# A change to a kernel

A Trainium2 kernel in raw Bass. Each change is traced through the code before it is run; then its result is given, and at the end why.

## The inputs

From the reference program:

~~~python
D_MODEL = 1024
BATCH = 1
SEQ = 512
DEPTH = 1
D_CONV = D_MODEL // 2
CONV_WIDTH = 31
M_INNER = D_MODEL // 2
M_HEADS = 4
M_HEAD_DIM = M_INNER // M_HEADS
QK_CONV_WIDTH = 4
CHUNK = 64
N_GROUPS = 4
E_PER_GROUP = 8
N_EXPERTS = N_GROUPS * E_PER_GROUP
TOP_K = 2
D_EXPERT = D_MODEL // 2
EXPERT_ROWS = 128
RMS_EPS = 1e-6
LN_EPS = 1e-5
IN_WIDTHS = (D_CONV, D_CONV, M_INNER, M_INNER, M_INNER, M_INNER, M_HEADS, M_HEADS, D_MODEL, D_MODEL)
D_IN = 2 * D_CONV + 4 * M_INNER + 2 * M_HEADS + 2 * D_MODEL
DEPTH_2 = 2
N_A_LAYERS = DEPTH_2 // 2
N_B_LAYERS = DEPTH_2 - N_A_LAYERS
A_HEADS = 8
A_DK = 128
A_DV = 128
A_CONV = 4
A_CHUNK = 64
A_QK = A_HEADS * A_DK
A_V = A_HEADS * A_DV
A_IN = 2 * A_QK + 2 * A_V + 2 * A_HEADS
B_HEADS = 16
B_KV_HEADS = 4
B_GROUP = B_HEADS // B_KV_HEADS
B_DH = 64
B_WINDOW = 128
B_BLOCK = 128
FFN_DIM = 2816
FFN_CONV = 3
EPS = 1e-6
_drawn_inputs = setup_inputs
def setup_inputs(seed=0):
    out = dict(first_inputs(seed))
    for name, value in second_inputs(seed + 1).items():
        if name != "x":
            out[name + "_2"] = value
    return out
def setup_inputs(seed=0):
    import zlib
    import numpy as np
    out = dict(_drawn_inputs(seed))
    spreads = {}
    factors = {'g_norm1': 6.671,
     'conv_dw_b': 5.256,
     'conv_ln_g': 8.0,
     'conv_ln_b': 6.669,
     'qk_conv_b': 7.338,
     'm_norm_g': 8.0,
     'g_norm2': 3.239,
     'b_rg': 8.0,
     'b_re': 8.0,
     'kv_norm_2': 3.631,
     'kv_b_2': 3.668,
     'b_norm_2': 6.147,
     'b_b_q_2': 8.0,
     'b_b_o_2': 9.834,
     'f_conv_b_2': 2.992,
     'b_sinks_2': 7.7}
    for name, (base, spread) in spreads.items():
        noise = np.random.default_rng([zlib.crc32(name.encode()), seed]).standard_normal(out[name].shape)
        drawn = base * np.exp(spread * noise) if base else spread * noise
        out[name] = __import__('jax').numpy.asarray(drawn.astype(out[name].dtype))
    for name, factor in factors.items():
        out[name] = (out[name] * factor).astype(out[name].dtype)
    return out
~~~

## The kernel

This version passes the check below. Parts that the changes do not touch are left out, as marked.

~~~python
from contextlib import ExitStack
import numpy as np
import concourse.bass as bass
from concourse import mybir
ALU = mybir.AluOpType
ACT = mybir.ActivationFunctionType
AX = mybir.AxisListType.X
F32 = mybir.dt.float32
F32R = mybir.dt.float32r
I32 = mybir.dt.int32
P = 128
D = 1024
# ... lines 13 to 55 left out
CONSTS = [("ident", P), ("ones", P), ("after", P), ("tri_strict", P), ("tri_incl", P),
# ... lines 57 to 105 left out
def build(nc, xt_in, wada, wall, wexp, w_if, w_router, w_ab, vecs, rows, b_if, cst_in, ints, att_bias, out_t):
# ... lines 107 to 110 left out
    with ctx:
        def sb(name, shape, dt=F32):
            return ctx.enter_context(nc.sbuf_tensor(name, shape, dt))
# ... lines 114 to 118 left out
        PS = ctx.enter_context(nc.psum_tensor("PS", [P, 8, 512], F32))
# ... lines 120 to 154 left out
        ident, ones = C("ident"), C("ones")
# ... lines 156 to 164 left out
        both = sb("both", [P, NG + E])
# ... lines 166 to 185 left out
        rs = [carve(NT) for _ in range(14)]
        r4 = [carve(NT, NG) for _ in range(3)]
        r8 = [carve(NT, EPG) for _ in range(5)]
        asg = [carve(NT, E) for _ in range(6)]
        onehot = [carve(NT, PAIR_ROWS) for _ in range(FIXED)]
        key = [carve(NT, 2) for _ in range(FIXED)]
# ... lines 192 to 194 left out
        er = [carve(E) for _ in range(10)]
# ... lines 196 to 327 left out
        def _(sp):
# ... lines 329 to 400 left out
                rwait(sp, S("m_pc"), done + m_done(-2, 1))
                gates(0, first)
                rwait(sp, S("m_pc"), done + m_done(-2, 3))
                up_second(before[1])
                up_first(0, first[0])
                rwait(sp, S("m_pc"), done + m_done(-2, 5))
                downs(before)
                rwait(sp, S("m_pc"), done + m_done(-1, 1))
                gates(1, second)
                rwait(sp, S("m_pc"), done + m_done(-1, 3))
                up_second(first[1])
                rwait(sp, S("m_pc"), done + m_done(-1, 5))
                downs(first)
                up_first(1, second[0])
            with sp.Fori(AHEAD, n) as d:
                done = 2 * PRODUCTS * d
                before, first, second = experts(2 * d - 1), experts(2 * d), experts(2 * d + 1)
                rwait(sp, S("m_pc"), done + m_done(-2, 3))
                up_second(before[1])
                rwait(sp, S("m_pc"), done + m_done(-2, 5))
                downs(before)
                gates(0, first)
                up_first(0, first[0])
                rwait(sp, S("m_pc"), done + m_done(-1, 3))
                up_second(first[1])
                rwait(sp, S("m_pc"), done + m_done(-1, 5))
                downs(first)
                gates(1, second)
                up_first(1, second[0])
            last = experts(2 * m + 1)
            rwait(sp, S("m_pc"), 2 * PRODUCTS * m + m_done(0, 3))
            up_second(last[1])
            rwait(sp, S("m_pc"), 2 * PRODUCTS * m + m_done(0, 5))
            downs(last)
            rwait(sp, S("m_sg"), 8 * n)
            for q in range(2):
                rwait(sp, S(f"xg{q}"), rows_in_at(None, n))
            sp.dma_start(wab[:], w_ab).then_inc(S("small2"), 16)
            for u in range(NU1, NU1 + 2):
                sp.dma_start(ring[:, u % 2], wall[u]).then_inc(S(f"unit{u % 2}"), 16)
            rwait(sp, S("sc0"), 32 * n + 16 * NT)
            sp.wait_ge(S("sc1"), 16 * (RESTS + NT))
            rwait(sp, S("m_pc"), 2 * PRODUCTS * n)
            for t in range(NT):
                sp.dma_start(A[:, 4 * t:4 * t + 4, :], y_asg.rearrange("(t p c) d -> t p (c d)", p=P, c=2)[t]).then_inc(S(f"to_A{t}"), 16)
            def load(u):
                if UNITS[u] in ("a_in7", "a_out0"):
                    sp.wait_ge(S("mm"), UNIT_USED[UNITS[u - 1]])
                    slot = 0
                else:
                    sp.wait_ge(S("mm"), UNIT_USED[UNITS[u - 2]])
                    slot = u % 2
                sp.dma_start(ring[:, slot], wall[u]).then_inc(S(f"unit{u % 2}"), 16)
            def load_up(layer):
                u0 = UIDX[f"up{layer}_0"]
                load(u0)
                load(u0 + 1)
                with sp.Fori(0, (FU - 3) // 2) as i:
                    for j in range(2):
                        sp.wait_ge(S("mm"), 8 * i + UNIT_USED[UNITS[u0 + j]])
                        sp.dma_start(ring[:, (u0 + j) % 2], wall[bass.ds(2 * i + u0 + 2 + j, 1)].rearrange("a p k n -> p (a k) n")).then_inc(S(f"unit{(u0 + j) % 2}"), 16)
                load(u0 + FU - 1)
            for u in range(NU1 + 2, UIDX["up0_0"]):
                if u == UIDX["a_out1"]:
                    sp.wait_ge(S("d_sm"), 2 * (NT - 1))
                load(u)
            load_up(0)
            for u in range(UIDX["down0_0"], UIDX["w_q1"] + 1):
                load(u)
            sp.wait_ge(S("xt"), 40)
            sp.dma_start(A[:, 12:20, :], att_bias.rearrange("p a b -> p (a b)").rearrange("p (a b) -> p a b", b=512)).then_inc(S("bias"), 16)
            for u in range(UIDX["w_q1"] + 1, UIDX["up1_0"]):
                load(u)
            load_up(1)
            for u in range(UIDX["down1_0"], NU):
                load(u)
            for q in range(NT):
                sp.wait_ge(S("h"), KD + q + 1)
                sp.dma_start(out_t[q], out_rows[:, q]).then_inc(S("out"), 16)
            sp.wait_ge(S("out"), 16 * NT)
# ... lines 481 to 486 stand in the diff
                freed(pe, g - 2)
                w = ring[:, unit_slot(name)]
                for j in range(4):
                    for k in range(k_tiles):
                        last = mm(PS[:, 4 * (g % 2) + j, :], w[:, k0 + k, j * P:(j + 1) * P], rhs(k), start=k == 0, stop=k == k_tiles - 1)
                    last.then_inc(S("mm"), 1)
            def wait_h(n):
                pe.wait_ge(S("h"), KD * (n + 1))
            def norm(n, bank):
                for k in range(KD):
                    pe.wait_ge(S("sq"), sq_count(n) + k + 1)
                    mm(PS[:, bank, :], ones, sq[:, k % 2, :], start=k == 0, stop=k == KD - 1).then_inc(S("sq_used"), 1)
            def norm_quarters(n):
                for k in range(KD):
                    g = QUARTER * (k % 4)
                    pe.wait_ge(S("sq"), sq_count(n) + k + 1)
                    last = mm(PS[g:g + QUARTER, NORM_BANK[n], :], ones[:, 0:QUARTER], A[:, k, :], start=k < 4, stop=k >= 4)
                last.then_inc(S("sq_used"), 1)
            def norm_total(n):
                pe.wait_ge(S("sq"), sq_count(n + 1))
                mm(PS[:, NORM_BANK[n], :], ones, sq[:, 0, :], start=True, stop=True).then_inc(S("sq_used"), 1)
            pe.wait_ge(S("small"), 32)
            norm(0, 0)
            def ada_rows(a):
                pe.wait_ge(S(ada_sem(a)), 16 * (1 if a < 4 else a // 2))
                w = ada_place(a)
                if 2 <= a < 6:
                    pe.wait_ge(S("ada_ev"), a - 1)
                for k in range(KD):
                    g = QUARTER * (k % 4)
                    last = mm(PS[g:g + QUARTER, ada_bank(a), :], sil_rows[:, k, :], w[:, k, :], start=k < 4, stop=k >= 4)
                last.then_inc(S("ada_row"), 1)
            def ada_cols(a, bank):
                if a < 6:
                    pe.wait_ge(S("ada_ev"), a + 1)
                else:
                    pe.wait_ge(S("ada_used"), a - 5)
                for j in range(4):
                    last = mm(PS[:, bank, 4 * a + j:4 * a + j + 1], ada_sums(a)[:, j * P:(j + 1) * P], ones[:, 0:1], start=True, stop=True)
                last.then_inc(S("ada_sum"), 1)
            pe.wait_ge(S("eps"), 7)
            for a in range(4):
                ada_rows(a)
                ada_cols(a, 1)
            def product(out, w, x_, first, last_):
                mm(out, w[0], x_[0], start=first, stop=False)
                mm(out, w[0], x_[1], start=False, stop=False)
                return mm(out, w[1], x_[0], start=False, stop=last_)
            def wait_split(n):
                pe.wait_ge(S("h_lo"), KD * (n + 1 + (MIX_SETS if n else 0)))
            for k in range(KD):
                pe.wait_ge(S("h_lo"), k + 1)
                last = product(PS[0:64, 4, :], (wif_hi[:, k, :], wif_lo[:, k, :]), (x_r[:, k, :], h_r[:, k, :]), k == 0, k == KD - 1)
            last.then_inc(S("if_mm"), 1)
            ada_rows(4)
            def v_rows():
                pe.wait_ge(S("ev_act"), 36)
                for t in range(NT):
                    for hd in range(MH):
                        last = nc.tensor.transpose(PS[:, t, hd * P:(hd + 1) * P], A[:, 16 + hd, t * P:(t + 1) * P], ident)
                last.then_inc(S("gT_mm"), 1)
            def conv_mean():
                pe.wait_ge(S("ev_act"), 38)
                pe.wait_ge(S("cv"), CT)
                for i in range(CT):
                    last = mm(PS[:, 0, :], ones, A[:, 40 + i, :], start=i == 0, stop=i == CT - 1)
                last.then_inc(S("cl_mm"), 1)
            def conv_var():
                for i in range(CT):
                    pe.wait_ge(S("cl_sq"), i + 1)
                    last = mm(PS[:, 3, :], ones, A[:, 4 + i, :], start=i == 0, stop=i == CT - 1)
                last.then_inc(S("cl_mm"), 1)
            def gate_columns():
                pe.wait_ge(S("g_rows"), 1)
                for t in range(NT):
                    last = nc.tensor.transpose(PS[:, 2, 256 + 4 * t:260 + 4 * t], gr[5][:, t * P:(t + 1) * P], ident[0:4, 0:4])
                last.then_inc(S("gT_mm"), 1)
            for g in range(10):
                if g == 1:
                    pe.wait_ge(S("if_ev"), 2)
# ... lines 567 to 623 left out
            def head_means():
                for hd in range(MH):
                    pe.wait_ge(S("ml_h"), 1 + hd + 1)
                    mm(PS[:, 4 + hd, :], ones, A[:, 8 + hd, :], start=True, stop=True).then_inc(S("ml_mu"), 1)
            def head_vars():
                for hd in range(MH):
                    pe.wait_ge(S("ml_sq"), hd + 1)
                    mm(PS[:, 4 + hd, :], ones, A[:, 12 + hd, :], start=True, stop=True).then_inc(S("ml_var"), 1)
# ... lines 632 to 659 left out
            def square_sums(ks):
                for k in ks:
                    g = QUARTER * (k % 4)
                    pe.wait_ge(S("sq"), sq_count(1) + k + 1)
                    last = mm(PS[g:g + QUARTER, 5, :], ones[:, 0:QUARTER], x2[k], start=k < 4, stop=k >= 4)
                return last
            for p in range(KD):
                if p == KD - 1:
                    pe.wait_ge(S("wg"), 5)
                    pe.wait_ge(S("xt"), KD - 2)
                    mm(PS[:, 7, 0:NG + E], ones, wshift[:, 0, 0:NG + E], start=True, stop=True).then_inc(S("logits"), 1)
# ... lines 671 to 688 left out
            for t in range(NT):
                last = mm(PS[:, 7, 64 + t:65 + t], sums_q[:, t * P:(t + 1) * P], ones[:, 0:1], start=True, stop=True)
            last.then_inc(S("logits"), 1)
            def tokens_T(t):
                if t >= 2:
                    pe.wait_ge(S("ht_ev"), t - 1)
                for k in range(KD):
                    last = nc.tensor.transpose(PS[:, 2 * (t % 2) + k // 4, (k % 4) * P:(k % 4 + 1) * P], x[:, k, t * P:(t + 1) * P], ident)
# ... lines 697 to 701 left out
            mm(PS[:, 7, 0:NT * E], ones, every, start=True, stop=True)
# ... lines 703 to 711 left out
            def rows_T(q, count, rest):
                pe.wait_ge(S(f"xg{q}"), count)
                for k in range(KD):
                    last = nc.tensor.transpose(PS[:, k // 4, (k % 4) * P:(k % 4 + 1) * P], xg[q][0][:, k // 4, (k % 4) * P:(k % 4 + 1) * P], ident)
# ... lines 716 to 718 left out
                for k in range(KD):
                    last = nc.tensor.transpose(PS[:, 2, k * QUARTER:(k + 1) * QUARTER], xg[q][1][:, k // 4, (k % 4) * P:(k % 4 + 1) * P], ident[QUARTER * q:QUARTER * (q + 1), QUARTER * q:QUARTER * (q + 1)])
# ... lines 721 to 734 left out
            def gate_and_up(d, q, rest):
# ... lines 736 to 750 left out
                for k in range(4):
                    last = nc.tensor.transpose(PS[:, 3, k * P:(k + 1) * P], hid_main[:, k * P:(k + 1) * P], ident)
                last.then_inc(S("m_tr"), 1 if rest else 2)
            def rest_T(d, q):
                pe.wait_ge(S("m_h"), 8 * d + (4 * q + 4))
                for k in range(2):
                    last = nc.tensor.transpose(PS[:, 4, k * HALF:(k + 1) * HALF], hid_rest[:, k * P:(k + 1) * P], ident[0:HALF, 0:HALF])
# ... lines 758 to 791 left out
            for t in range(NT):
                pe.wait_ge(S("y_sum"), t + 1)
                for k in range(KD):
                    last = nc.tensor.transpose(PS[:, k, t * P:(t + 1) * P], A[:, 16 + 2 * t + k // 4, (k % 4) * P:(k % 4 + 1) * P], ident)
# ... lines 796 to 803 left out
            def sgroup(g, rhs, frees=False, sums=None, emptied=None):
                name = GROUPS[g][0][0]
                freed(pe, g - 2)
                for j in range(4):
# ... lines 808 to 817 left out
                    if sums is not None:
                        pe.wait_ge(S("ev_dve"), EMPTIED[g - 1][1] - 4 + j + 1)
                        pe.wait_ge(S("l_sq"), sums + j + 1)
                        mm(PS[:, 4 * ((g + 1) % 2) + j, :], ones, sq[:, (sums + j) % 2, :], start=True, stop=True).then_inc(S("l_mm"), 1)
# ... lines 822 to 868 left out
                        last.then_inc(S("mm"), 1)
            def gate_rows(ks):
                for k in ks:
                    last = product(PS[0:2 * DH, 4, :], (wab_hi[:, k, :], wab_lo[:, k, :]), h_split(k), k == 0, k == KD - 1)
                return last
            gate_rows(FIRST_KS)
            norm_quarters(3)
            gate_rows(LAST_KS[:1])
            norm_total(3)
            gate_rows(LAST_KS[1:]).then_inc(S("ab_mm"), 1)
            pe.wait_ge(S("ab_ev"), 1)
            a_tile(4)
            pe.wait_ge(S("ab_ev"), 2)
            for t in range(NT):
                last = nc.tensor.transpose(PS[:, 7, 16 * t:16 * t + 16], ab_rows[:, t * P:(t + 1) * P], ident[0:2 * DH, 0:2 * DH])
            last.then_inc(S("ab_mm"), 1)
            a_tile(5)
            pe.wait_ge(S("std"), 4)
            a_tile(6)
            pe.wait_ge(S("ab_ev"), 3)
            a_tile(7)
            for g in range(2, 7):
                sgroup(G_AIN + g, h_split, sums=4 * (g - 2) if g < 6 else None, emptied=4 * (g - 3) if 3 <= g < 7 else None)
            freed(pe, G_AIN + 5)
            pe.wait_ge(S("l_ev"), 16)
            pe.wait_ge(S("g"), 1)
            for c in range(NT):
                last = mm(PS[:, 7, 8 * c:8 * c + 8], C("tri_incl"), dl[1][:, c, :], start=True, stop=True)
            last.then_inc(S("gc_mm"), 1)
            pe.wait_ge(S("a_silu"), 24)
            for t in range(NT):
                if t == 1:
                    pe.wait_ge(S("gc"), 1)
                if t >= 2:
                    pe.wait_ge(S("vt"), t - 1)
                for hd in range(DH):
                    last = nc.tensor.transpose(PS[:, 4 + 2 * (t % 2) + hd // 4, (hd % 4) * P:(hd % 4 + 1) * P], A[:, 46 + hd, t * P:(t + 1) * P], ident)
                last.then_inc(S("vk_mm"), 1)
            def heads(bank, lhs, rhs, sets=(0, 1)):
                for hd in range(4 * sets[0], 4 * sets[-1] + 4):
                    last = mm(PS[:, bank + hd // 4, (hd % 4) * P:(hd % 4 + 1) * P], lhs(hd), rhs(hd), start=True, stop=True)
                return last
            def row_sums(c):
                heads(6 * ((c + 1) % 2), lambda hd: dl[1][:, c, hd:hd + 1].broadcast_to([P, P]), lambda hd: C("tri_incl")).then_inc(S("d_gc"), 1)
            freed(pe, G_AIN + 6)
            pe.wait_ge(S("l_n"), 16)
            for t in range(NT):
                if t == 2:
                    pe.wait_ge(S("vt"), NT)
                    row_sums(0)
                if t >= 2:
                    pe.wait_ge(S("kt"), t - 1)
                for hd in range(DH):
                    last = nc.tensor.transpose(PS[:, 2 * (t % 2) + hd // 4, (hd % 4) * P:(hd % 4 + 1) * P], A[:, 8 + hd, t * P:(t + 1) * P], ident)
                last.then_inc(S("vk_mm"), 1)
            pe.wait_ge(S("kt"), NT - 1)
            row_sums(1)
            pe.wait_ge(S("kt"), NT)
            for c in range(NT):
                cols = slice(c * P, (c + 1) * P)
                if c + 2 < NT:
                    pe.wait_ge(S("d_arg"), c + 1)
                    row_sums(c + 2)
                if c:
                    pe.wait_ge(S("d_ua"), 2 * c - 1)
                heads(2, lambda hd: A[:, 8 + hd, cols], lambda hd: A[:, 8 + hd, cols]).then_inc(S("d_kk"), 1)
                if c:
                    pe.wait_ge(S("d_ua"), 2 * c)
                heads(4, lambda hd: A[:, 8 + hd, cols], lambda hd: A[:, hd, cols]).then_inc(S("d_kk"), 1)
            pe.wait_ge(S("wg"), 7)
            pe.wait_ge(S("d_arg"), NT)
            for j, bank in enumerate(LATE_BANKS):
                for k in range(KD):
                    last = mm(PS[:, bank, :], ring[:, 0, k, j * P:(j + 1) * P], x[:, k, :], start=k == 0, stop=k == KD - 1)
                last.then_inc(S("mm"), 1)
            pe.wait_ge(S("d_ua"), 2 * NT)
            freed(pe, G_AIN + 7)
            pe.wait_ge(S("d_X"), 1)
            for c in range(NT):
                for hd in range(DH):
# ... lines 949 to 965 stand in the diff
                pe.wait_ge(S("d_lv"), c + 1)
# ... lines 967 to 978 stand in the diff
                if c >= 2:
                    pe.wait_ge(S("d_la"), 3 * NT + c)
                heads(2 * (c % 2), lambda hd: k_exp[c][:, hd, :], lambda hd: inv[c][:, hd, :]).then_inc(S("d_lm"), 1)
            def o_transposed(c):
                pe.wait_ge(S("o"), 2 * c + 1)
                for hd in range(DH):
                    last = nc.tensor.transpose(PS[:, 2 * (c % 2) + hd // 4, (hd % 4) * P:(hd % 4 + 1) * P], o_tok[:, hd, :], ident)
                last.then_inc(S("d_ot"), 1)
            pe.wait_ge(S("d_qk"), 2 * NT + 2)
            for c in range(NT):
                cols = slice(c * P, (c + 1) * P)
                o = 2 * (c % 2)
                if c == 0:
                    for s in range(2):
                        heads(4, lambda hd: inv[0][:, hd, :], lambda hd: v_tok[0][:, hd, :], (s,)).then_inc(S("d_um"), 1)
                    pe.wait_ge(S("d_la"), 4 * NT + 1)
                else:
                    for s in range(2):
                        pe.wait_ge(S("d_S"), 2 * (c - 1) + s + 1)
                        for hd in range(4 * s, 4 * s + 4):
                            out = PS[:, 4 + s, (hd % 4) * P:(hd % 4 + 1) * P]
                            mm(out, inv[c][:, hd, :], v_tok[c][:, hd, :], start=True, stop=False)
                            last = mm(out, kw[:, hd, cols], inv[c - 1][:, hd, :], start=False, stop=True)
                        last.then_inc(S("d_um"), 1)
                for s in range(2):
                    pe.wait_ge(S("d_vs"), 2 * c + s + 1)
                    if c + 1 < NT:
                        heads(6, lambda hd: k_tok[c][:, hd, :], lambda hd: sq[:, s, (hd % 4) * P:(hd % 4 + 1) * P], (s,)).then_inc(S("d_sm"), 1)
                if c >= 2:
                    pe.wait_ge(S("o"), 2 * c - 2)
                for s in range(2):
                    for hd in range(4 * s, 4 * s + 4):
                        out = PS[:, o + s, (hd % 4) * P:(hd % 4 + 1) * P]
                        if c:
                            mm(out, q_dec[:, hd, cols], inv[c - 1][:, hd, :], start=True, stop=False)
                        last = mm(out, attn[c][:, hd, :], sq[:, s, (hd % 4) * P:(hd % 4 + 1) * P], start=not c, stop=True)
                    last.then_inc(S("d_om"), 1)
                if c:
                    o_transposed(c - 1)
            def o_split(k, cols=slice(0, T)):
                return hid_r[:, k, cols], h_r[:, k, cols]
            def out_part(j, half, ks):
                cols = slice(256 * half, 256 * half + 256)
                for k in ks:
                    last = product(PS[:, 4 * (G_AOUT % 2) + j, cols], w_split(unit_slot("a_out0"), k, slice(j * P, (j + 1) * P)), o_split(k, cols), k == 0, k == KD - 1)
                return last
            pe.wait_ge(S("o"), 2 * NT - 2)
            pe.wait_ge(S("h_lo"), KD * (2 + MIX_SETS) + 4)
            pe.wait_ge(S("w_lo"), split_count(UIDX["a_out0"], 1))
            freed(pe, G_AOUT - 2)
            out_part(0, 0, range(4))
            o_transposed(NT - 1)
            out_part(0, 0, range(4, KD))
            out_part(1, 0, range(KD))
            wait_split(2)
            for j in range(2):
                out_part(j, 1, range(KD)).then_inc(S("mm"), 1)
            for j in range(2, 4):
                pe.wait_ge(S("w_lo"), split_count(UIDX["a_out0"], j))
                for k in range(KD):
                    last = product(PS[:, 4 * (G_AOUT % 2) + j, :], w_split(unit_slot("a_out0"), k, slice(j * P, (j + 1) * P)), o_split(k), k == 0, k == KD - 1)
                last.then_inc(S("mm"), 1)
            sgroup(G_AOUT + 1, o_split, frees=True)
            def ffn(layer, g_up, g_dn, split, n):
                u0 = UIDX[f"up{layer}_0"]
                first_tile(g_up, split, n)
                other_tiles(g_up, range(2, 4))
                pe.wait_ge(S("std"), n + 1)
                sgroup(g_up + 1, h_split)
                with pe.Fori(0, (FU - 3) // 2) as i:
                    for j in range(2):
                        pe.wait_ge(S("ev_dve"), 8 * i + EMPTIED[g_up + j][1])
                        for t in range(4):
                            pe.wait_ge(S("w_lo"), 8 * i + split_count(u0 + 2 + j, t))
                            for k in range(KD):
                                last = product(PS[:, 4 * ((g_up + j) % 2) + t, :], w_split((u0 + j) % 2, k, slice(t * P, (t + 1) * P)), h_split(k), k == 0, k == KD - 1)
                            last.then_inc(S("mm"), 1)
                sgroup(g_up + FU - 1, h_split)
                for m in range(2):
                    g = g_dn + m
                    freed(pe, g - 2)
                    for ui in range(3):
                        u = UIDX[f"down{layer}_{3 * m + ui}"]
# ... lines 1062 to 1083 left out
            for t in range(NT):
                last = mm(PS[:, 3, t:t + 1], rstd[0:1, t * P:(t + 1) * P], ones[0:1, 0:1], start=True, stop=True)
# ... lines 1086 to 1098 left out
            def weights_T(u):
# ... lines 1100 to 1102 left out
                for i in range(4):
                    for kk in range(0 if u // KVH else 1, 2):
                        n = 2 * i + kk
                        last = nc.tensor.transpose(PS[:, 4 + n // 4, (n % 4) * P:(n % 4 + 1) * P], A[:, p_at(u) + n // 4, (n % 4) * P:(n % 4 + 1) * P], ident)
# ... lines 1107 to 1118 left out
            def rows_out(u):
                pe.wait_ge(S("at_on"), u + 1)
                for i in range(2):
                    last = nc.tensor.transpose(PS[:, 6 + u % 2, 256 + i * P:256 + (i + 1) * P], o_rows(u)[:, i * P:(i + 1) * P], ident)
# ... lines 1123 to 1159 left out
            for q in range(NT):
                mm(PS[:, 4 + q, 0:P], ones, squares[:, 0, q * P:(q + 1) * P], start=True, stop=False)
            for q in range(NT):
                pe.wait_ge(S("sq"), sq_count(7) + KD - 1 + q + 1)
                mm(PS[:, 4 + q, 0:P], ones, squares[:, KD - 1, q * P:(q + 1) * P], start=False, stop=True).then_inc(S("sq_used"), 1)
        @block.scalar
        def _(act):
# ... lines 1167 to 1254 left out
                    act.wait_ge(S("mm"), out_tile(q - 4))
# ... lines 1256 to 1386 left out
                    act.wait_ge(S("mm"), tile_done(u - 1, j) if free_count is None else free_count)
# ... lines 1388 to 1565 left out
            def ffn(layer, g_up):
# ... lines 1567 to 1589 left out
                act.wait_ge(S("mm"), UNIT_USED[f"up{layer}_{FU - 1}"])
                hidden(range(13, FT))
                for u in range(5):
                    for j in range(4):
                        w_hi(UIDX[f"down{layer}_{u}"] + 1, j)
# ... lines 1595 to 1664 left out
        def _(dve):
# ... lines 1666 to 1737 left out
            any_rows = ident[0:SPLIT_ROWS].rearrange("p (a b) -> p a b", a=1).broadcast_to([SPLIT_ROWS, MH, P])
            link(tt(max_rows.rearrange("p (a b) -> p a b", b=P), any_rows, any_rows, ALU.subtract))
            tt(max_of.rearrange("p (a b) -> p a b", b=P), ident[0:SPLIT_ROWS, 0:4].rearrange("p (a b) -> p a b", b=1).broadcast_to([SPLIT_ROWS, MH, P]),
               ident[0:SPLIT_ROWS, 32:36].rearrange("p (a b) -> p a b", b=1).broadcast_to([SPLIT_ROWS, MH, P]), ALU.add)
# ... lines 1742 to 1786 left out
            cp(group_of.rearrange("p (a b) -> p a b", b=QUARTER), ident[0:4, 0:4].rearrange("p (a b) -> p a b", b=1).broadcast_to([4, MH, QUARTER])).then_inc(S("em"), 1)
# ... lines 1788 to 1827 left out
            cp(inverse_of.rearrange("p (a b) -> p a b", b=P), ident.rearrange("p (a b) -> p a b", b=QUARTER)[:, :, 0:1].broadcast_to([P, MH, P]))
# ... lines 1829 to 1846 left out
                dve.wait_ge(S("mm"), out_tile(q))
# ... lines 1848 to 1914 left out
            tt(both[:], ident[:, 0:NG + E], ident[:, HALF:HALF + NG + E], ALU.add).then_inc(S("eps"), 1)
# ... lines 1916 to 2254 left out
            def ffn(layer, g_up, g_dn):
# ... lines 2256 to 2295 left out
                for m in range(2):
                    u = UIDX[f"down{layer}_{3 * m}"]
# ... lines 2298 to 2410 left out
        def _(pool):
# ... lines 2412 to 2498 left out
def pack(I):
# ... lines 2500 to 2502 left out
    def put(name, *slabs):
        o = 0
        for s in slabs:
            wall[UIDX[name], :, o:o + s.shape[1]] = s
            o += s.shape[1]
# ... lines 2508 to 2522 left out
    for l in range(2):
        up, dn = g["f_w_up_2"][l], g["f_w_down_2"][l]
        for i in range(FU):
            u = np.concatenate([slab(up, 0, 8, 256 * i, 256), slab(up, 0, 8, FF + 256 * i, 256)], 2)
            put(f"up{l}_{i}", u)
        for m in range(2):
            for i in range(3):
                put(f"down{l}_{3 * m + i}", slab(dn, 8 * i, 8 if i < 2 else FT - 16, 512 * m))
# ... lines 2531 to 2547 left out
    vecs = np.concatenate([feat(np.ascontiguousarray(src[n])) for n, _ in VECS], 1)
    assert vecs.shape == (P, NVEC)
# ... lines 2550 to 2555 left out
    cst = np.concatenate([np.eye(P), np.ones((P, P)), np.where(f < p, NEG, 0.0), (p < f) * 1.0, (p <= f) * 1.0,
# ... lines 2557 to 2568 left out
def kernel(**inputs):
# ... lines 2570 to 2573 left out
    handles = {name: nc.dram_tensor(name, list(v.shape), mybir.dt.from_np(v.dtype), kind="ExternalInput").ap() for name, v in arrays.items()}
# ... lines 2575 to 2578 left out
~~~

## The check

Each version is built for the chip and then run in the instruction-level simulator with its race detector on. The run must end, and the outputs must be finite and agree with the reference within bounds. A version can fail by a data race, a semaphore race, a deadlock, NaN or inf, wrong values, a read of memory that it has not written, or a refusal by the build. The simulator fills memory that was never written with NaN and refuses most reads of bytes that still belong to an earlier tile.

## Change 1, to the kernel above

~~~diff
--- before.py
+++ after.py
@@ -481,6 +481,9 @@
         @block.tensor
         def _(pe):
             mm = nc.tensor.matmul
+            def spare(out, n):
+                for _ in range(n):
+                    mm(out, ident[:, 0:out.shape[0]], ones, start=True, stop=True)
             def group(g, k_tiles, rhs, k0=0):
                 name = GROUPS[g][0][0]
                 unit_here(pe, name)
@@ -949,17 +952,20 @@
                     for lo in (0, 64):
                         last = mm(PS[lo + 32:lo + 64, c, hd * 32:hd * 32 + 32], inv[c][lo:lo + 32, hd, lo + 32:lo + 64], inv_t[lo:lo + 32, DH * c + hd, 0:32], start=True, stop=True)
                 last.then_inc(S("d_lm"), 1)
+            spare(PS[0:64, 3, 256:384], 7)
             pe.wait_ge(S("d_X"), 3)
             for c in range(NT):
                 pe.wait_ge(S("d_la"), c + 2)
                 for hd in range(DH):
                     for lo in (0, 64):
                         mm(PS[lo:lo + 32, 4 + c, hd * 32:hd * 32 + 32], q5[lo:lo + 64, c, hd * 32:hd * 32 + 32], inv[c][lo:lo + 64, hd, lo + 32:lo + 64], start=True, stop=True)
+                spare(PS[0:64, 3, 256:384], 2)
             pe.wait_ge(S("d_X"), 4)
             for c in range(NT):
                 for hd in range(DH):
                     last = mm(PS[0:64, 4 + c, 256 + hd * 32:288 + hd * 32], inv[c][0:64, hd, 0:64], q5[0:64, c, hd * 32:hd * 32 + 32], start=True, stop=True)
                 last.then_inc(S("d_lm"), 1)
+                spare(PS[0:64, 3, 256:384], 2)
             for c in range(NT):
                 if c == 0:
                     pe.wait_ge(S("d_X"), 5)
@@ -967,12 +973,14 @@
                 for hd in range(DH):
                     last = mm(PS[64:128, c, hd * 64:hd * 64 + 64], inv[c][0:64, hd, 64:128], inv_t[0:64, DH * c + hd, :], start=True, stop=True)
                 last.then_inc(S("d_lm"), 1)
+                spare(PS[0:64, 3, 256:384], 2)
             for c in range(NT):
                 pe.wait_ge(S("d_lv"), NT + c + 1)
                 pe.wait_ge(S("d_la"), NT + 2 * c + 3)
                 for hd in range(DH):
                     last = mm(PS[0:64, 4 + c, hd * 64:hd * 64 + 64], q6[64:128, c, hd * 64:hd * 64 + 64], inv[c][64:128, hd, 64:128], start=True, stop=True)
                 last.then_inc(S("d_lm"), 1)
+                spare(PS[0:64, 3, 256:384], 2)
             pe.wait_ge(S("ke"), NT)
             for c in range(NT):
                 pe.wait_ge(S("d_lv"), 2 * NT + c + 1)
~~~

### Trace

1. Hunks in diff order.
- Hunk 1 defines `spare(out, n)`: n matmuls of `ident[:, 0:64]` by `ones`, start and stop both True, no wait, no increment.
- Hunk 2 adds 7 spares after the first block loop and 2 per trip (8 in all) in the loop that waits on `d_la`.
- Hunk 2 also adds 2 per trip in the `PS[0:64, 4 + c, 256 + ...]` loop and 2 per trip in the `PS[64:128, c, ...]` loop (the latter call stands in hunk 3).
- Hunk 3 also adds 2 per trip in the `q6` loop.
- Every spare writes `PS[0:64, 3, 256:384]`: bank 3, quadrants 0 and 1. No semaphore count changes.

2. Operands. `out.shape[0]` is 64, so the stationary operand is [128, 64], the moving one [128, 128] and the output [64, 128] fp32. That is 512 bytes inside one bank. `ident` and `ones` are constants loaded long before and used by PE earlier (`norm`, `tokens_T`). TensorE may read SBUF and write PSUM. Legal, and finite: the result is all ones.

3. Does a spare destroy a value still needed? Bank 3, columns 256 to 383, partitions 0 to 63 before this point held `heads(2, ...)` output, heads 4 to 7. `pe.wait_ge(S("d_ua"), 2 * NT)` comes after those products, and `freed(pe, G_AIN + 7)` follows. `LATE_BANKS` is left out, so whether bank 3 holds a late tile is not visible; `freed` stands before the block loops in either case. First loop, c=3: columns hd*32 up to 7*32+31 = 255. The bytes are disjoint from 256:384.

4. Later writers of bank 3. The `PS[64:128, c, hd*64...]` loop at c=3 uses partitions 64 to 127, quadrants 2 and 3: disjoint from the spares even by quadrant. The final `heads(2 * (c % 2), ...)` at c=1 writes banks 2 and 3 whole, start=True, after the last spare on PE; matmuls complete in program order by the Trainium skill's TensorE page. So the ones left behind are overwritten before anything uses that region. Values survive.

5. Accumulation bits: a spare's start clears bits of bank 3 in quadrants 0 and 1. No group is open there: each block matmul is start and stop in one. Closed.

6. Who reads bank 3 while spares run? First loop, trip c=3: writes go to `PS[32:64, 3, 0:256]` (lo=0) and `PS[96:128, 3, 0:256]` (lo=64), then `last.then_inc(S("d_lm"), 1)`. That increment releases an evacuation on another engine, since PE has no read port for PSUM. The next PE instructions are the seven spares, with no wait between: `spare(PS[0:64, 3, 256:384], 7)` precedes `pe.wait_ge(S("d_X"), 3)`. So the reader of quadrant 1, bank 3, can be running while PE writes quadrant 1, bank 3.

7. Do different columns save it? The PSUM page of the Trainium skill says any two engines on one bank and one 32-partition quadrant collide even at disjoint columns, and that the chip raises an error instead of stalling. Partitions 32 to 63 are shared by both accesses. Nothing on PE orders the spares after that read: the first wait tied to it is `d_la` >= c+2 in the next loop.

8. Spares inside the second loop: after trip 0 PE has seen only `d_la` >= 2; by the form `c + 2` the c=3 value, 5, is seen only at trip 3. If, as that indexing suggests, each step marks one tile's evacuation, then the pairs after trips 0, 1 and 2 may also meet the bank 3 read.

9. Third-loop spares come after `d_la` >= 5, and its readers use banks 4 to 7. Fourth-loop readers use bank 3 quadrants 2 and 3 only. Fifth-loop spares follow the same quadrants. These are quiet.

10. Unseen: the evacuating instruction and its exact partitions are left out. It must at least cover 32:64, as the product there feeds the later blocks. Could the checker compare bytes alone? Then steps 3 and 4 leave nothing to flag. The check counts a PSUM bank conflict as a race, so the bank rule applies.

11. No wait is added, so no cycle arises; counts are unchanged. The likeliest first failure is the seven spares against the evacuation of bank 3, tile c=3, same quadrant, unordered: a bank conflict. The forecast is a data race, with some doubt over the unseen reader and the checker's granularity.

Verdict before the run: it fails with a data race (chance of passing: 36 in 100).

### Result

The version failed with a data race.

~~~text
PsumBankConflict: PSUM bank conflict (core 0): Activation READ(PS) and the earlier PE WRITE(PS) both use PSUM bank 3, partitions 32-63, and nothing orders them: the earlier instruction is PE instruction #3885 and engine Activation is only synchronized with PE instructions through #3878.
Prior Instruction I-4531 :  PE Matmult out=[dt.float32@PS_set+1792:[[4096, 64], [1, 128]]] in=[dt.float32@cst_set+128:[[862, 128], [1, 128]], dt.float32@cst_set:[[862, 128], [1, 64]]] start_tensor_calc=True stop_tensor_calc=True tile_size=(128, 64) tile_position=(0, 0) 
Current Instruction I-9727 : ACT Activation wait:S[d_lm]>=4 out=[dt.float32@A_set+1080576:[[32768, 32], [1, 256]]] in=[dt.float32@PS_set+132608:[[4096, 32], [1, 256]], 0, 1, 0] func=ActivationFunctionType.Copy 
~~~

## Trying a fix

Steps 6 and 7 found it: Activation's `d_lm` >= 4 read is the c=3 evacuation, and PE #3879 to #3885 are the seven spares. Step 8's pairs share the slip. Quadrant 0 of bank 3 keeps both sites filled without delaying PE behind `d_la`.

~~~diff
--- before.py
+++ after.py
@@ -953,5 +953,5 @@
                         last = mm(PS[lo + 32:lo + 64, c, hd * 32:hd * 32 + 32], inv[c][lo:lo + 32, hd, lo + 32:lo + 64], inv_t[lo:lo + 32, DH * c + hd, 0:32], start=True, stop=True)
                 last.then_inc(S("d_lm"), 1)
-            spare(PS[0:64, 3, 256:384], 7)
+            spare(PS[0:32, 3, 256:384], 7)
             pe.wait_ge(S("d_X"), 3)
             for c in range(NT):
@@ -960,5 +960,5 @@
                     for lo in (0, 64):
                         mm(PS[lo:lo + 32, 4 + c, hd * 32:hd * 32 + 32], q5[lo:lo + 64, c, hd * 32:hd * 32 + 32], inv[c][lo:lo + 64, hd, lo + 32:lo + 64], start=True, stop=True)
-                spare(PS[0:64, 3, 256:384], 2)
+                spare(PS[0:32, 3, 256:384], 2)
             pe.wait_ge(S("d_X"), 4)
             for c in range(NT):
~~~

The first block loop writes only quadrants 1 and 3 of bank 3, so its readers likely leave quadrant 0 alone. `ident[:, 0:out.shape[0]]` shrinks with the output, and no count changes. Later spares keep 64 partitions: `d_la` >= 5 likely covers the reported read. The remaining risk is a left-out reader of bank 3, in quadrant 0 early or in quadrant 1 later. Chance of passing: 86 in 100.

The patched version passed the check.

The run confirms that the check accepts both pre-`d_X` >= 4 spare sites in quadrant 0; the patched version was not run on a chip. The patch cures the reported conflict and keeps every spare, with no wait added; each write at these two sites covers 32 partitions instead of 64. "Step 8's pairs share the slip" and the `d_la` >= 5 cover are guesses at left-out lines. Neither hunk was tested alone.

## Why change 1 failed

The rule is the one in the Trainium skill's PSUM page: two engines in one bank and one quadrant need an order between them, whatever the columns. Before the change, the next printed PE writes went to banks 4 to 7, so they could not meet the read in bank 3.

A run on a chip would be harmed if the two overlap in time: that page measures TensorE-write against ScalarE-read as `PSUM_COLLISION`, and colliding readers mostly get wrong data.

The trace in hindsight. Steps 6 and 7 decided it.

Step 3 is false where it says columns 256 to 383 held "`heads(2, ...)` output, heads 4 to 7". With `bank + hd // 4` and `(hd % 4) * P`, those columns of bank 3 are head 6 alone. The finding does not rest on this.

Step 9's "Fifth-loop spares follow the same quadrants" is false if it means quadrants 2 and 3: those spares write `PS[0:64, 3, 256:384]`, which is quadrants 0 and 1.

Steps 6 to 10 rested in part on left-out readers, step 7 where it ties `d_la` to the bank 3 read. The message settles that reader's engine, the partitions of the read that it names, and that the checker works by bank and quadrant. Step 8's guess about the `d_la` pairs stays unconfirmed: the patched version moves them to `PS[0:32, ...]` together with the seven, so no run shows whether they alone would fail.

To carry over. When a PE write is added, even one whose result is unused, check its PSUM bank and 32-partition quadrants against every access by another engine that nothing orders with it, even where the columns are disjoint. An evacuation already released by an earlier increment and not yet waited for is such an access.
